# Transformer layers with attention, retention, gated recurrence and routed experts

A Trainium2 kernel in raw Bass, and a series of changes to it. Each change is traced through the code, then its result is given.

Each engine runs its own instruction stream inside one block, and semaphores are the only order between the streams. Most weights arrive by DMA in a ring of 12 slots counted by `w_full` and by `w_used` or, for the experts, `moe_used`, and PSUM banks change hands through `claim`, `full`, `release` and `freed` over `bank_full` and `bank_free`. The vector and scalar engines reuse regions of `big`, `tmp` and `sm` from layer to layer, with `link` or a counted semaphore where one engine overwrites bytes that it has just read or written. The last layer's experts take `nblk` blocks of 64 token slots, the first begun before a loop over the others: the tensor engine gathers, multiplies by the expert weights and transposes through banks 4 to 7, which the other two engines empty, and scatters into banks 0 to 3. The last block's transposes and scatter stand after the loop.

## The inputs

The reference program's inputs, by name, type and shape:

~~~text
x: float32 [1, 256, 1024]
c: float32 [1, 1024]
ctx: float32 [1, 256, 1024]
c_ctx: float32 [1024]
mod_w: float32 [2, 1024, 6144]
mod_b: float32 [2, 6144]
norm1_g: float32 [2, 1024]
norm2_g: float32 [2, 1024]
ev_w_in: float32 [1, 1024, 3072]
ev_w_out: float32 [1, 1024, 1024]
sc_conv_w: float32 [1, 3, 512]
da_q_norm: float32 [1, 64]
da_k_norm: float32 [1, 64]
da_lq1: float32 [1, 64]
da_lk1: float32 [1, 64]
da_lq2: float32 [1, 64]
da_lk2: float32 [1, 64]
da_subln_g: float32 [1, 128]
od_w_in: float32 [1, 1024, 2048]
od_w_out: float32 [1, 1024, 1024]
pool_w: float32 [1, 4, 128, 128]
pool_scale: float32 [1, 512]
ret_decay_f: float32 [1, 4]
ret_decay_b: float32 [1, 4]
ret_gn_g: float32 [1, 128]
ffn_w_up: float32 [2, 1024, 5632]
ffn_conv_w: float32 [2, 3, 2816]
ffn_conv_b: float32 [2, 2816]
ffn_w_down: float32 [2, 2816, 1024]
c_2: float32 [1, 1024]
w_ada_2: float32 [1, 1024, 6144]
b_ada_2: float32 [1, 6144]
g_pre_mix_2: float32 [1, 1024]
g_post_mix_2: float32 [1, 1024]
w_in_2: float32 [1, 1024, 3584]
attn_norm_w_2: float32 [1, 512]
hgrn_lb_2: float32 [2, 512]
hgrn_norm_w_2: float32 [1, 512]
w_out_2: float32 [1, 1024, 1024]
g_pre_ffn_2: float32 [1, 1024]
g_post_ffn_2: float32 [1, 1024]
w_router_2: float32 [1, 1024, 32]
b_router_2: float32 [1, 32]
w_gu_2: float32 [1, 32, 1024, 2048]
b_gu_2: float32 [1, 32, 2048]
w_down_2: float32 [1, 32, 1024, 1024]
b_down_2: float32 [1, 32, 1024]
~~~

## The kernel

This version passes the check below. Parts that the changes do not touch are left out, as marked.

~~~python
from contextlib import ExitStack
import numpy as np
import concourse.bass as bass
from concourse import mybir
ALU = mybir.AluOpType
ACT = mybir.ActivationFunctionType
AX = mybir.AxisListType
F32 = mybir.dt.float32
I32 = mybir.dt.int32
P = 128
D = 1024
DC = D // P
S = 256
T2 = 512
FFN = 2816
FC = FFN // P
EPS = 1e-6
LAM0 = 0.2
NE = 32
CAP = 64
MAXB = S * 4 // CAP + NE
RING = 12
SLOT = 2048
GUC = 8
HC = 32
VEC = [("cin", 16), ("c2", 8), ("mod_b0", 48), ("mod_b1", 48), ("mod_b2", 48),
# ... lines 27 to 32 left out
TAB = [("ident", 128), ("ones", 256), ("bd64", 128), ("rot", 128), ("cos", 256), ("sin", 256),
       ("tri", 128), ("hmask", 128), ("rbase", 256), ("iota", CAP), ("bidx", MAXB + 1),
       ("hreset", 256), ("eps", 1)]
LATE = [("cnt", 512), ("neg", 512), ("invc", 1024)]
def offsets(spec):
    at, out = 0, {}
    for name, n in spec:
        out[name] = (at, n)
        at += n
    return out, at
VOFF, NV = offsets(VEC)
TOFF, NT = offsets(TAB)
# ... lines 45 to 79 left out
def program(nc, xin, vec, tab, late, brouter, mod_w, ev_w_in, ev_w_out, od_w_in, od_w_out, pool_w,
            ffn_w_up, ffn_w_down, w_ada, w_in2, w_out2, w_router, w_gu, w_down, out):
    with ExitStack() as ctx:
        def sb(name, shape, dt=F32):
            return ctx.enter_context(nc.sbuf_tensor(name, shape, dt))
        def sem(name):
            return ctx.enter_context(nc.semaphore(name))
# ... lines 87 to 89 left out
        big = sb("big", [P, 24, T2])
        tmp = sb("tmp", [P, 6, T2])
        vecs = sb("vecs", [P, NV])
        tabs = sb("tabs", [P, NT])
        modv = sb("modv", [P, 3, 48, 2])
        gsc = sb("gsc", [P, 6, DC, 2])
        cs = sb("cs", [P, 24])
        sm = sb("sm", [P, 128])
        brow = sb("brow", [1, NE])
        rows = sb("rows", [2, 2, 256])
        topi = sb("topi", [P, 8], mybir.dt.uint32)
        wr = sb("wr", [P, DC, NE])
        itab = sb("itab", [P, 3, MAXB + 1], I32)
        bank = [ctx.enter_context(nc.psum_tensor(f"bank{i}", [P, 512], F32)) for i in range(8)]
        def V(name, a=0, b=None):
            at, n = VOFF[name]
            return vecs[:, at + a:at + (n if b is None else b)]
        def V1(name, i=0):
            return V(name, i, i + 1)
        def C(name, a=0, b=None):
            at, n = TOFF[name]
            return tabs[:, at + a:at + (n if b is None else b)]
        ident, ones, bd64, rotm = C("ident"), C("ones", 0, P), C("bd64"), C("rot")
        def late_row(i):
            return xT[:, i, S:T2]
        cnt, neg, invc = [[late_row(i) for i in r] for r in (range(2), range(2, 4), range(4, 8))]
        def Qh(h):
            return big[:, h, :]
        def Kh(h):
            return big[:, 4 + h, :]
        def Vt(tt):
            return big[:, 8 + tt, :]
        def Yc(j):
            return big[:, 12 + j, :]
        def Oh(h):
            return big[:, 16 + h, :]
# ... lines 126 to 130 left out
        def G(name):
            if name not in names:
                names[name] = sem(name)
            return names[name]
# ... lines 135 to 138 left out
        def full(eng, key):
            b, n = turn[key]
            eng.wait_ge(bank_full[b], n + 1)
            return bank[b]
        def freed(eng, key):
            b, n = turn[key]
            eng.wait_ge(bank_free[b], n + 1)
        def release(ins, key):
            ins.then_inc(bank_free[turn[key][0]], 1)
        block = ctx.enter_context(nc.Block())
        def colsrc(w, c0, n=256, k0=0, k1=8):
            return (w[128 * k0:128 * k1, c0:c0 + n].rearrange("(k p) n -> p k n", p=P), (k1 - k0) * n)
        UNITS = [(h, qt) for h in range(4) for qt in range(4)]
        A2 = [(h, qt) for h in range(8) for qt in range(2)]
        NORM = [(0, 0, T2), (0, 3, T2), (1, 0, T2), (1, 3, S), (2, 0, S), (2, 3, S)]
        def half(i):
            return big[:, i // 2, S * (i % 2):S * (i % 2) + S]
        RK = [big[:, 0, :], big[:, 1, :]]
        RQ = [big[:, 2, 0:S], big[:, 2, S:T2]]
        RV = [big[:, 3 + i, :] for i in range(4)]
        RG = [big[:, 7 + j // 2, S * (j % 2):S * (j % 2) + S] for j in range(4)]
        RCAT = [big[:, 9 + j // 2, S * (j % 2):S * (j % 2) + S] for j in range(8)]
        RO = [big[:, 13 + j // 2, S * (j % 2):S * (j % 2) + S] for j in range(4)]
        RD = [big[:, 15 + 2 * h:17 + 2 * h, :].rearrange("p a s -> p (a s)") for h in range(4)]
        RS = [half(30 + h) for h in range(4)]
        DISTF = tmp[:, 0:2, :].rearrange("p a s -> p (a s)")
        DISTB = tmp[:, 2:4, :].rearrange("p a s -> p (a s)")
        EXPB = tmp[:, 4:6, :].rearrange("p a s -> p (a s)")
        MASKF, MASKB = big[:, 23, :], big[:, 13, :]
        QA = [half(i) for i in range(4)]
        KA = [half(4 + i) for i in range(4)]
        VA = [big[:, 4 + i, :] for i in range(2)]
        IR = [big[:, 6 + i, :] for i in range(2)]
        QE = [half(16 + i) for i in range(4)]
        KE = [half(20 + i) for i in range(4)]
        KD = [half(24 + i) for i in range(4)]
        GR = [half(28 + i) for i in range(4)]
        CAT2 = [half(32 + i) for i in range(8)]
        OA = QA
        OR = KA
        Y2 = [half(i) for i in range(8)]
        YF = CAT2
        KDT = half(40)
        AM = half(41)
        ST = big[:, 21:23, :].rearrange("p a (n e) -> p (a n) e", e=P)
        def DECAY(h):
            return sm[:, 64 + 8 * h:72 + 8 * h]
        H2 = big[:, 0:4, :].rearrange("p a b -> p (a b)").rearrange("p (t k m) -> p t k m", t=2, k=8)
        XG = big[:, 4, :].rearrange("p (k s) -> p k s", k=8)
        GL = big[:, 5, :]
        LI = big[:, 6, :]
        SI = big[:, 7, :]
        AC = big[:, 8, :].rearrange("p (k s) -> p k s", k=8)
        YT = big[:, 9, :].rearrange("p (k s) -> p k s", k=8)
        YK = big[0:CAP, 10:12, :]
        SGT = big[0:CAP, 12, 0:S]
        SEL = big[:, 12, S:S + 128].rearrange("p (t s) -> p t s", t=2)
        SGS = big[:, 12, S + 128:S + 256].rearrange("p (t s) -> p t s", t=2)
# ... lines 197 to 209 left out
        MOE = {}
        @block.tensor
        def _(pe):
            pending = [0]
            def mm(o, l, r, start, stop, inc=None):
                ins = pe.matmul(o, l, r, start=start, stop=stop, skip_group_check=True)
                if inc is not None:
                    ins.then_inc(inc, 1)
                elif pending[0]:
                    ins.then_inc(w_used, 1)
                    pending[0] -= 1
                return ins
            def claim(key, b=None):
                if b is None:
                    b = ringbank[0] % 4
                    ringbank[0] += 1
                turn[key] = (b, turns[b])
                if turns[b]:
                    pe.wait_ge(bank_free[b], turns[b])
                turns[b] += 1
                return bank[b], bank_full[b]
            def slot(src):
                n = len(stream)
                stream.append(src)
                pe.wait_ge(w_full[n % RING], 16 * (n // RING + 1))
                return wring[:, n % RING, :]
            def done():
                pending[0] += 1
            def stat(key, mat, srcs, waits):
                bk, fl = claim(key)
                for i, s in enumerate(srcs):
                    waits(i)
                    last = i == len(srcs) - 1
                    mm(bk[:, 0:s.shape[-1]], mat, s, i == 0, last, fl if last else None)
            def norm(n):
                T = NORM[n][2]
                stat(("stat", n), ones, [hT[:, c, 0:T] for c in range(DC)],
                     lambda c: pe.wait_ge(G("x_squared"), DC * n + c + 1))
            seen = [0]
            def hwait(n, c):
                if DC * n + c + 1 > seen[0]:
                    seen[0] = DC * n + c + 1
                    pe.wait_ge(G("h_ready"), seen[0])
            def modulation(m):
                w = (mod_w[0], mod_w[1], w_ada[0])[m].rearrange("(p t) n -> p t n", t=8)
                wid = 2 if m < 2 else 1
                def turn_rows(s):
                    if s == 0:
                        claim(("mod", m), 7)
                    freed(pe, ("mr", m, s))
                    for i in range(2):
                        j = 2 * s + i
                        ins = pe.transpose(bank[7][:, wid * j:wid * j + wid],
                                           rows[0:wid, s % 2, P * i:P * i + P], C("ident")[0:wid, 0:wid])
                    if s == 23:
                        ins.then_inc(bank_full[7], 1)
                for s in range(24):
                    ws = slot((w[:, :, 256 * s:256 * s + 256], 2048)).rearrange("p (k n) -> p k n", k=8)
                    bk, fl = claim(("mr", m, s))
                    for t in range(8):
                        lhs = cs[:, 2 * t:2 * t + 2] if m < 2 else cs[:, 16 + t:17 + t]
                        mm(bk[0:wid, 0:256], lhs, ws[:, t, :], t == 0, t == 7, fl if t == 7 else None)
                    done()
                    if s:
                        turn_rows(s - 1)
                    yield
                turn_rows(23)
            def project(keys, src, n, T, wait=True, first=0, tok0=0):
                ws = slot(src).rearrange("p (k n) -> p k n", k=8)
                for cc, key in enumerate(keys):
                    bk, fl = claim(key)
                    for k in range(DC):
                        if wait:
                            hwait(n, k)
                        mm(bk[:, 0:T], ws[:, k, P * cc:P * cc + P], hT[:, k, tok0:tok0 + T],
                           k == 0, k == DC - 1, fl if k == DC - 1 else None)
                done()
# ... lines 287 to 311 left out
            def ffn(l, T):
                n = 1 + 2 * l
                norm(n)
                for jj in range(FC // 2):
                    project([("fa", l, 2 * jj + i) for i in range(2)], colsrc(ffn_w_up[l], 256 * jj), n, T)
                    project([("fb", l, 2 * jj + i) for i in range(2)], colsrc(ffn_w_up[l], FFN + 256 * jj), n, T)
                contract(("dn", l), ffn_w_down[l], [big[:, j, 0:T] for j in range(FC)], T,
                         lambda j: freed(pe, ("fb", l, j)))
# ... lines 320 to 328 left out
            def qk_stat(c):
                freed(pe, ("qk", c))
                stat(("qks", c), bd64, [tmp[:, c % 2, :]], lambda i: None)
            def qk_rot(c):
                pe.wait_ge(G("qk_norm"), c + 1)
                bk, fl = claim(("rot", c))
                mm(bk[:, 0:S], rotm, big[:, c, 0:S], True, True, fl)
# ... lines 336 to 561 left out
            def wslot(s, e):
                n = base + s
                pe.wait_ge(w_full[n % RING], e * 16 + 16 * (n // RING + 1))
                return wring[:, n % RING, :]
            def xmm(o, l, r, start, stop, inc=None):
                ins = pe.matmul(o, l, r, start=start, stop=stop, skip_group_check=True)
                if inc is not None:
                    ins.then_inc(inc, 1)
            def gather(n, b1, inc):
                pe.wait_ge(G("sel"), b1)
                pe.wait_ge(bank_free[6], n)
                for k in range(DC):
                    for tt in range(2):
                        last = k == DC - 1 and tt == 1
                        xmm(bank[6][:, CAP * k:CAP * k + CAP], H2[:, tt, k, :], SEL[:, tt, :],
                            k == 0 and tt == 0, tt == 1,
                            bank_full[6] if last else inc if (k == 0 and tt == 0) else None)
            def gate_up(ts, e, nfree, first=None, early=()):
                for t in ts:
                    ws = wslot(t, e)
                    for j in range(16):
                        bk = bank[4 + j // 8]
                        if t == 0 and j % 8 == 0:
                            pe.wait_ge(bank_free[4 + j // 8], nfree[j // 8])
                        if t == ts[-1] and j == 13:
                            for sm_, n in early:
                                pe.wait_ge(sm_, n)
                        jj = j % 8
                        inc = None
                        if t == 7 and jj == 7:
                            inc = bank_full[4 + j // 8]
                        elif t < 7 and j == 15:
                            inc = G("moe_used")
                        elif t == 0 and j == 0:
                            inc = first
                        xmm(bk[:, CAP * jj:CAP * jj + CAP], ws[:, P * j:P * j + P], XG[:, t, :],
                            t == 0 and jj == 0, t == 7, inc)
            def down(e, n7, b1):
                pe.wait_ge(G("moe_act"), b1)
                pe.wait_ge(bank_free[7], n7)
                for s in range(4):
                    ws = wslot(GUC + s, e).rearrange("p (j n) -> p j n", j=2)
                    for i in range(2):
                        for c in range(DC):
                            k = 2 * s + i
                            last = i == 1 and c == DC - 1
                            xmm(bank[7][:, CAP * c:CAP * c + CAP], ws[:, i, P * c:P * c + P], AC[:, k, :],
                                k == 0 and c == 0, k == 7,
                                (bank_full[7] if s == 3 else G("moe_used")) if last else None)
            def turn_y():
                for c in range(DC):
                    ins = pe.transpose(bank[6 + c // 4][0:CAP, P * (c % 4):P * (c % 4) + P], YT[:, c, :], ident)
                    if c % 4 == 3:
                        ins.then_inc(bank_full[6 + c // 4], 1)
            def turn_g():
                for tt in range(2):
                    ins = pe.transpose(bank[6][0:CAP, P * tt:P * tt + P], SGS[:, tt, :], ident)
                ins.then_inc(bank_full[6], 1)
            def scatter(ny6, ny7, inc=None):
                pe.wait_ge(bank_free[6], ny6)
                pe.wait_ge(bank_free[7], ny7)
                for c in range(DC):
                    xmm(bank[c // 2][:, S * (c % 2):S * (c % 2) + S],
                        YK[:, c // 4, P * (c % 4):P * (c % 4) + P], SGT, False, False, None if c < DC - 1 else inc)
            pe.wait_ge(G("tables"), 2)
            gather(t6, 1, None)
            nblk = pe.value_load(itab[0:1, 2, MAXB:MAXB + 1], min_val=NE, max_val=MAXB - 1)
            pe.wait_ge(bank_free[6], t6 + 1)
            gate_up(range(8), 0, (t4, t5))
            gather(t6 + 1, 2, G("moe_used"))
            down(0, t7, 1)
            with pe.Fori(1, nblk) as b:
                e = pe.value_load(itab[0:1, 0, bass.ds(b, 1)], min_val=0, max_val=NE - 1)
                pe.wait_ge(bank_free[6], b * 3 + (t6 - 1))
                gate_up([0], e, (b + t4, b + t5), G("moe_used"), [(bank_free[7], b * 2 + (t7 - 1))])
                turn_y()
                gate_up(range(1, 4), e, None, None, [(bank_free[6], b * 3 + t6), (G("gsel"), b)])
                turn_g()
                gate_up(range(4, 8), e, None)
                gather(b * 3 + (t6 + 1), b + 2, G("moe_used"))
                scatter(b * 3 + (t6 + 1), b * 2 + t7)
                down(e, b * 2 + t7, b + 1)
            pe.wait_ge(G("loop_end"), 2)
            turn_y()
            pe.wait_ge(G("rows_last"), 1)
            pe.wait_ge(G("gsel_last"), 1)
            turn_g()
            scatter(nblk * 3 + (t6 + 1), nblk * 2 + t7, G("moe_done"))
            for c in range(DC):
                pe.wait_ge(G("fin_sq"), c + 1)
                if c == 0:
                    pe.wait_ge(bank_free[4], nblk + t4)
                mm(bank[4][:, 0:S], ones, hT[:, c, 0:S], c == 0, c == DC - 1, G("fin_stat") if c == DC - 1 else None)
        @block.scalar
        def _(act):
            chain = [0]
            def link(ins):
                chain[0] += 1
                ins.then_inc(G("act_chain"), 1)
                act.wait_ge(G("act_chain"), chain[0])
            def A(o, i, f, **kw):
                return act.activation(o, i, f, **kw)
            def rstd(key, o, n, width):
                bk = full(act, key)
                r = A(o, bk[:, 0:width], ACT.Ln, scale=1.0 / n, bias=C("eps"))
                release(r, key)
                freed(act, key)
                return A(o, o, ACT.Exp, scale=-0.5)
            def norm(n, ready):
                m, part, T = NORM[n]
                for c in range(DC):
                    ready(c)
                    A(hT[:, c, 0:T], xT[:, c, 0:T], ACT.Square).then_inc(G("x_squared"), 1)
                rstd(("stat", n), tmp[:, 0, 0:T], D, T).then_inc(G("rstd"), 1)
                act.wait_ge(G("gsc"), m + 1)
                for c in range(DC):
                    act.wait_ge(G("x_scaled"), DC * n + c + 1)
                    for hf in range(T // S):
                        ins = A(hT[:, c, S * hf:S * hf + S], hT[:, c, S * hf:S * hf + S], ACT.Identity,
                                scale=gsc[:, n, c, hf:hf + 1], bias=modv[:, m, 8 * part + c, hf:hf + 1])
                    ins.then_inc(G("h_ready"), 1)
            def ffn(l, T):
                for j in range(FC):
                    bk = full(act, ("fa", l, j))
                    if j >= 4:
                        freed(act, ("fb", l, j - 4))
                    A(tmp[:, j % 4, 0:T], bk[:, 0:T], ACT.Identity, scale=V1(f"fcw_{l}", FC + j),
                      bias=V1(f"fcb_{l}", j)).then_inc(G("ffn_mid"), 1)
                    if j % 2:
                        for i in (j - 1, j):
                            freed(act, ("fa", l, i))
                            A(tmp[:, i % 4, 0:T], tmp[:, i % 4, 0:T], ACT.Silu).then_inc(G("ffn_silu"), 1)
            def take_rows(m, s):
                bk = full(act, ("mr", m, s))
                w = 2 if m < 2 else 1
                release(A(rows[0:w, s % 2, :], bk[0:w, 0:256], ACT.Copy), ("mr", m, s))
            act.dma_start(vecs[:, :], vec).then_inc(G("params"), 16)
            act.dma_start(tabs[:, :], tab).then_inc(G("params"), 16)
            act.dma_start(wr[:, :, :], w_router[0].rearrange("(k p) e -> p k e", p=P)).then_inc(G("params"), 16)
            act.dma_start(brow[:, :], brouter).then_inc(G("params"), 16)
            act.wait_ge(G("params"), 64)
            A(cs[:, 0:24], vecs[:, 0:24], ACT.Silu).then_inc(G("cond"), 1)
            for s in range(24):
                take_rows(0, s)
            bk = full(act, "lam")
            release(A(sm[:, 2:4], bk[:, 0:2], ACT.Exp), "lam")
            act.wait_ge(G("x_loaded"), 16)
            norm(0, lambda c: None)
            def qk_rstd(c):
                if c >= 2:
                    act.wait_ge(G("qk_norm"), c - 1)
                rstd(("qks", c), tmp[:, 2 + c % 2, :], 64, T2).then_inc(G("qk_rstd"), 1)
# ... lines 714 to 726 left out
            def exps(u):
                h, qt = UNITS[u]
                w = T2 if qt < 2 else S
                act.wait_ge(G("att_max"), u + 1)
                if u >= 2:
                    full(act, ("pt", u - 2))
                for m in range(2):
                    bk = full(act, ("s", u, m))
                    release(A(tmp[:, 2 * (u % 2) + m, 0:w], bk[:, 0:w], ACT.Exp, scale=0.125,
                              bias=sm[:, 8 + 8 * (u % 2) + m:9 + 8 * (u % 2) + m],
                              accum_out=sm[:, 10 + 8 * (u % 2) + m:11 + 8 * (u % 2) + m]), ("s", u, m))
            def copy_pt(u):
                h, qt = UNITS[u]
                w = T2 if qt < 2 else S
                bk = full(act, ("pt", u))
                if u >= 2:
                    full(act, ("o", u - 2))
                release(A(tmp[:, 4 + u % 2, 0:w], bk[:, 0:w], ACT.Copy), ("pt", u))
            def copy_o(u):
                h, qt = UNITS[u]
                bk = full(act, ("o", u))
                release(A(Oh(h)[:, P * qt:P * qt + P], bk[:, 0:P], ACT.Copy), ("o", u))
            def copy_c(pr):
                for j in (2 * pr, 2 * pr + 1):
                    bk = full(act, ("g", 1, j))
                    release(A(big[:, 20 + j, :], bk[:, :], ACT.Copy), ("g", 1, j))
            m1 = list(range(24))
            for u in range(len(UNITS) + 2):
                if u < len(UNITS):
                    exps(u)
                if u == 1:
                    copy_c(0)
                if u == 10:
                    copy_c(1)
                for _ in range(1 + (u % 2)):
                    if m1:
                        take_rows(1, m1.pop(0))
                if 1 <= u <= len(UNITS):
                    copy_pt(u - 1)
                if u >= 2:
                    copy_o(u - 2)
            freed(act, ("o", len(UNITS) - 1))
            full(act, ("g", 0, 3))
# ... lines 770 to 790 left out
            for h in range(4):
                if h:
                    act.wait_ge(G("rd_done"), h)
                A(RD[h], DISTF, ACT.Exp, scale=sm[:, 24 + h:25 + h])
                A(EXPB, DISTB, ACT.Exp, scale=sm[:, 28 + h:29 + h]).then_inc(G("decays"), 1)
            for j in range(4):
                bk = full(act, ("rg", j))
                release(A(RG[j], bk[:, 0:S], ACT.Silu), ("rg", j))
            for s in range(4):
                take_rows(2, s)
            for g in range(4):
                bk = full(act, ("rp", g))
                release(A(RCAT[g], bk[:, 0:S], ACT.Copy), ("rp", g))
            for h in range(4):
                for s in range(4 * h + 4, 4 * h + 8):
                    take_rows(2, s)
                bk = full(act, ("ro", h))
                A(RO[h], bk[:, 0:S], ACT.Copy)
                release(A(hT[:, h, 0:S], bk[:, 0:S], ACT.Square), ("ro", h))
            for s in range(20, 24):
                take_rows(2, s)
            for h in range(4):
                rstd(("ros", h), RS[h], P, S).then_inc(G("ro_rstd"), 1)
            norm(3, lambda c: freed(act, ("wo1", c)))
            ffn(1, S)
            act.wait_ge(G("lb_diff"), 1)
            A(sm[:, 32:36], sm[:, 32:36], ACT.Sigmoid).then_inc(G("lb"), 1)
# ... lines 818 to 827 left out
            for tag, dst in (("va", VA), ("ir", IR)):
                for s in range(2):
                    for tt in range(2):
                        bk = full(act, (tag, s, tt))
                        release(A(dst[tt][:, 256 * s:256 * s + 256], bk[:, 0:256], ACT.Copy), (tag, s, tt))
            for h in range(4):
                act.wait_ge(G("forget"), h + 1)
                A(CAT2[h], KD[h], ACT.Ln).then_inc(G("log_f"), 1)
            for h in range(4):
                act.wait_ge(G("scanned"), h + 1)
                A(CAT2[h], CAT2[4 + h], ACT.Exp)
                A(DECAY(h), CAT2[4 + h].rearrange("p (n c) -> p n c", c=HC)[:, :, HC - 1], ACT.Exp)
                link(A(KD[h], KD[h], ACT.Exp))
                A(CAT2[4 + h], CAT2[4 + h], ACT.Exp, scale=-1.0).then_inc(G("exp_b"), 1)
            def a_exp(u):
                h, qt = A2[u]
                w = P * (qt + 1)
                act.wait_ge(G("a_max"), u + 1)
                A(tmp[:, u % 2, 0:w], tmp[:, u % 2, 0:w], ACT.Exp,
                  bias=sm[:, 9 + 4 * (u % 2):10 + 4 * (u % 2)]).then_inc(G("a_exp"), 1)
            def a_copy(u):
# ... lines 849 to 897 left out
            for tt in range(2):
                act.wait_ge(G("neg_top"), tt + 1)
                A(rt[:, 32 * tt:32 * tt + 32], lg[:, tt, :], ACT.Exp, bias=sm[:, 104 + tt:105 + tt]).then_inc(G("gate_exp"), 1)
            t6 = MOE["turns"][6]
            def take_x(n):
                act.wait_ge(bank_full[6], n)
                A(XG, bank[6][:, :].rearrange("p (k s) -> p k s", k=8), ACT.Copy).then_inc(bank_free[6], 1)
            def sig(b1):
                act.wait_ge(G("glu_in"), b1)
                A(SI, GL, ACT.Sigmoid, scale=1.702).then_inc(G("glu_sig"), 1)
            def take_y(n):
                act.wait_ge(bank_full[6], n)
                A(YK[:, 0, :], bank[6][0:CAP, :], ACT.Copy).then_inc(bank_free[6], 1)
            def take_g(n):
                act.wait_ge(bank_full[6], n)
                A(SGT, bank[6][0:CAP, 0:S], ACT.Copy).then_inc(bank_free[6], 1)
            act.wait_ge(G("tables"), 2)
            nblk = act.value_load(itab[0:1, 2, MAXB:MAXB + 1], min_val=NE, max_val=MAXB - 1)
            take_x(t6 + 1)
            sig(1)
            take_x(t6 + 2)
            with act.Fori(1, nblk) as b:
                take_y(b * 3 + t6)
                take_g(b * 3 + (t6 + 1))
                sig(b + 1)
                take_x(b * 3 + (t6 + 2))
            A(sm[:, 126:127], sm[:, 32:33], ACT.Copy).then_inc(G("loop_end"), 1)
            take_y(nblk * 3 + t6)
            A(sm[:, 126:127], sm[:, 32:33], ACT.Copy).then_inc(G("rows_last"), 1)
            take_g(nblk * 3 + (t6 + 1))
            act.wait_ge(G("moe_done"), 1)
            for c in range(DC):
                A(YF[c], bank[c // 2][:, S * (c % 2):S * (c % 2) + S], ACT.Copy)
                A(hT[:, c, 0:S], bank[c // 2][:, S * (c % 2):S * (c % 2) + S], ACT.Square).then_inc(G("fin_sq"), 1)
            act.wait_ge(G("fin_stat"), 1)
            link(A(tmp[:, 0, 0:S], bank[4][:, 0:S], ACT.Ln, scale=1.0 / D, bias=C("eps")))
            A(tmp[:, 0, 0:S], tmp[:, 0, 0:S], ACT.Exp, scale=-0.5).then_inc(G("fin_rstd"), 1)
        @block.vector
        def _(dve):
            chain = [0]
            v = dve
            def link(ins):
                chain[0] += 1
                ins.then_inc(G("dve_chain"), 1)
                dve.wait_ge(G("dve_chain"), chain[0])
            def TT(o, a, b, op):
                return v.tensor_tensor(o, a, b, op)
            def TS(o, a, s1, s2, op0, op1=None):
                return v.tensor_scalar(o, a, s1, s2, op0, op1) if op1 is not None else v.tensor_scalar(o, a, s1, None, op0)
            def STT(o, a, s1, b, op0, op1):
                return v.scalar_tensor_tensor(o, a, s1, b, op0, op1)
            MUL, ADD, SUB = ALU.mult, ALU.add, ALU.subtract
            def modulation(m):
                w = 2 if m < 2 else 1
                key = ("mod", m)
                bk = full(dve, key)
                release(TT(modv[:, m, :, 0:w], bk[:, 0:48 * w].rearrange("p (j w) -> p j w", w=w),
                           V(f"mod_b{m}").unsqueeze(2).to_broadcast([P, 48, w]), ADD), key)
                freed(dve, key)
                gains = (("n1_0", "n2_0"), ("n1_1", "n2_1"), ("gpm", "gpf"))[m]
                for i in range(2):
                    ins = STT(gsc[:, 2 * m + i, :, 0:w], modv[:, m, 24 * i + 8:24 * i + 16, 0:w], 1.0,
                              V(gains[i]).unsqueeze(2).to_broadcast([P, DC, w]), ADD, MUL)
                ins.then_inc(G("gsc"), 1)
            def norm(n):
                T = NORM[n][2]
                dve.wait_ge(G("rstd"), n + 1)
                for c in range(DC):
                    TT(hT[:, c, 0:T], xT[:, c, 0:T], tmp[:, 0, 0:T], MUL).then_inc(G("x_scaled"), 1)
            def residual(tag, m, part, T):
                for c in range(DC):
# ... lines 969 to 973 left out
            def seg(ap, T):
                return ap[:, 0:T].rearrange("p (g s) -> p g s", s=S)
            def ffn(l, T):
                for j in range(FC):
                    t = seg(tmp[:, j % 4, :], T)
                    bk = seg(full(dve, ("fa", l, j)), T)
                    dve.wait_ge(G("ffn_mid"), FC * l + j + 1)
                    link(STT(t[:, :, 1:S], bk[:, :, 0:S - 1], V1(f"fcw_{l}", j), t[:, :, 1:S], MUL, ADD))
                    release(STT(t[:, :, 0:S - 1], bk[:, :, 1:S], V1(f"fcw_{l}", 2 * FC + j), t[:, :, 0:S - 1],
                                MUL, ADD), ("fa", l, j))
                    if j % 2:
                        for i in (j - 1, j):
                            bk = full(dve, ("fb", l, i))
                            dve.wait_ge(G("ffn_silu"), FC * l + i + 1)
                            release(TT(big[:, i, 0:T], tmp[:, i % 4, 0:T], bk[:, 0:T], MUL), ("fb", l, i))
                residual(("dn", l), l, 5, T)
# ... lines 990 to 997 left out
            def qk_norm(c):
                dve.wait_ge(G("qk_rstd"), c + 1)
                STT(big[:, c, :], big[:, c, :], V("qg") if c < 4 else V("kg"), tmp[:, 2 + c % 2, :],
                    MUL, MUL).then_inc(G("qk_norm"), 1)
            def turn_pairs(x, t, key):
                bk = full(dve, key)
                release(TT(t, bk[:, 0:S], C("sin"), MUL), key)
                link(TT(x, x, C("cos"), MUL))
                return TT(x, x, t, ADD)
# ... lines 1007 to 1058 left out
                link(STT(Oh(h), Oh(h), V("subln"), tmp[:, h, :], MUL, MUL))
                TS(Oh(h), Oh(h), 1.0 - LAM0, None, MUL).then_inc(G("o_normed"), 1)
            residual("wo0", 0, 2, T2)
            norm(1)
            ffn(0, T2)
            norm(2)
            dve.wait_ge(G("x_scaled"), 3 * DC)
            for kt in range(2):
                s_ = slice(S * kt, S * kt + S)
                TS(DISTF[:, s_], C("rbase"), -128.0 * kt, 0.0, ADD, ALU.max)
                TS(MASKF[:, s_], C("rbase"), -128.0 * kt, 0.0, ADD, ALU.is_ge)
                TS(MASKB[:, s_], C("rbase"), -128.0 * kt, 0.0, ADD, ALU.is_le)
                link(TS(DISTB[:, s_], C("rbase"), -1.0, 128.0 * kt, MUL, ADD))
# ... lines 1072 to 1075 left out
            ins.then_inc(G("dist"), 1)
            for h in range(4):
                dve.wait_ge(G("decays"), h + 1)
                TT(RD[h][:, 0:T2], RD[h][:, 0:T2], MASKF, MUL)
                link(TT(EXPB[:, 0:T2], EXPB[:, 0:T2], MASKB, MUL))
                TT(RD[h], RD[h], EXPB, ADD).then_inc(G("rd_done"), 1)
            dve.wait_ge(G("rd_done"), 4)
            for i in range(4):
                x = RK[i][:, 0:S] if i < 2 else RQ[i - 2]
                turn_pairs(x, EXPB[:, S * i:S * i + S], ("rrot", i)).then_inc(G("r_rope"), 1)
            for u in range(8):
                bk = full(dve, ("ra", u))
                if u == 0:
                    dve.wait_ge(G("rd_done"), 4)
                if u >= 4:
                    full(dve, ("ro", (u - 4) // 2))
# ... lines 1092 to 1117 left out
            for h in range(4):
                freed(dve, ("frg", h))
                TS(KD[h], KE[h], sm[:, 36 + h:37 + h], sm[:, 32 + h:33 + h], MUL, ADD).then_inc(G("forget"), 1)
            dve.wait_ge(G("forget"), 4)
            for h in range(4):
                TS(KE[h], KD[h], -1.0, 1.0, MUL, ADD)
            for h in range(4):
                dve.wait_ge(G("log_f"), h + 1)
                link(v.tensor_tensor_scan(CAT2[4 + h], C("hreset"), CAT2[h], 0.0, MUL, ADD))
                b3 = CAT2[4 + h].rearrange("p (n c) -> p n c", c=HC)
                TT(KD[h].rearrange("p (n c) -> p n c", c=HC), b3[:, :, HC - 1:HC].to_broadcast([P, S // HC, HC]), b3,
                   SUB).then_inc(G("scanned"), 1)
            def gates(h):
                dve.wait_ge(G("exp_b"), h + 1)
                freed(dve, ("qr", h))
                TT(QE[h], QE[h], CAT2[h], MUL)
                link(TT(KD[h], KE[h], KD[h], MUL))
                link(TT(KE[h], KE[h], CAT2[4 + h], MUL))
                TS(sm[:, 120:121], sm[:, 32:33], 1.0, None, MUL).then_inc(G("g_ready"), 1)
            def a_max(u):
                h, qt = A2[u]
                w = P * (qt + 1)
                o = 8 + 4 * (u % 2)
                bk = full(dve, ("as", u))
                if u >= 2:
                    full(dve, ("apt", u - 2))
                release(STT(tmp[:, u % 2, 0:w], bk[:, 0:w], 0.125, neg[qt][:, 0:w], MUL, ADD), ("as", u))
                freed(dve, ("as", u))
                link(v.tensor_reduce(sm[:, o:o + 1], tmp[:, u % 2, 0:w], AX.X, ALU.max))
                TS(sm[:, o + 1:o + 2], sm[:, o:o + 1], -1.0, None, MUL).then_inc(G("a_max"), 1)
# ... lines 1148 to 1194 left out
            def post(gain, part, rs, ys, sig):
                for c in range(DC):
                    link(STT(ys[c], ys[c], V1(gain, c), rs, MUL, MUL))
                    STT(xT[:, c, 0:S], ys[c], modv[:, 2, 8 * part + c, 0:1], xT[:, c, 0:S], MUL, ADD).then_inc(sig, 1)
# ... lines 1199 to 1255 left out
            t4, t5, t6, t7 = MOE["turns"][4:8]
            def select(e, b, before):
                if before is not None:
                    dve.wait_ge(bank_full[6], before)
                for tt in range(2):
                    ins = TS(SEL[:, tt, :], C("iota"), offt[:, bass.ds(b, 1)], posn[:, tt, bass.ds(e, 1)], ADD,
                             ALU.is_equal)
                ins.then_inc(G("sel"), 1)
            def gselect(e, b, done, before, ready):
                if before is not None:
                    dve.wait_ge(bank_full[6], before)
                for tt in range(2):
                    ins = TS(SGS[:, tt, :], C("iota"), offt[:, bass.ds(b, 1)], posn[:, tt, bass.ds(e, 1)], ADD,
                             ALU.is_equal)
                ins.then_inc(G("gsel_raw"), 1)
                dve.wait_ge(G("gsel_raw"), done)
                for tt in range(2):
                    ins = TS(SGS[:, tt, :], SGS[:, tt, :], gate[:, tt, bass.ds(e, 1)], None, MUL)
                ins.then_inc(ready, 1)
            g3 = GL.rearrange("p (j s) -> p j s", s=CAP)
            l3 = LI.rearrange("p (j s) -> p j s", s=CAP)
            def activate(e, f4, f5, b5):
                dve.wait_ge(bank_full[4], f4)
                TT(g3, bank[4][:, :].rearrange("p (j s) -> p j s", s=CAP),
                   V("bgu")[:, bass.ds(e * 16, 8)].unsqueeze(2).to_broadcast([P, 8, CAP]), ADD).then_inc(bank_free[4], 1)
                dve.wait_ge(bank_free[4], f4)
                TS(GL, GL, 7.0, None, ALU.min).then_inc(G("glu_in"), 1)
                dve.wait_ge(bank_full[5], f5)
                TT(l3, bank[5][:, :].rearrange("p (j s) -> p j s", s=CAP),
                   V("bgu")[:, bass.ds(e * 16 + 8, 8)].unsqueeze(2).to_broadcast([P, 8, CAP]), ADD).then_inc(bank_free[5], 1)
                dve.wait_ge(bank_free[5], f5)
                TS(LI, LI, 7.0, -7.0, ALU.min, ALU.max).then_inc(G("lin"), 1)
                dve.wait_ge(G("lin"), b5 * 2 + 1)
                STT(LI, LI, 1.0, GL, ADD, MUL).then_inc(G("lin"), 1)
                dve.wait_ge(G("lin"), b5 * 2 + 2)
                dve.wait_ge(G("glu_sig"), b5 + 1)
                TT(AC, l3, SI.rearrange("p (j s) -> p j s", s=CAP), MUL).then_inc(G("moe_act"), 1)
            def take_down(e, n7):
                dve.wait_ge(bank_full[7], n7)
                TT(YT, bank[7][:, :].rearrange("p (j s) -> p j s", s=CAP),
                   V("bdn")[:, bass.ds(e * 8, 8)].unsqueeze(2).to_broadcast([P, 8, CAP]), ADD).then_inc(bank_free[7], 1)
            def take_y(n7):
                dve.wait_ge(bank_full[7], n7)
                v.tensor_copy(YK[:, 1, :], bank[7][0:CAP, :]).then_inc(bank_free[7], 1)
            dve.wait_ge(G("tables"), 2)
            nblk = dve.value_load(itab[0:1, 2, MAXB:MAXB + 1], min_val=NE, max_val=MAXB - 1)
            select(0, 0, None)
            e1 = dve.value_load(itab[0:1, 0, 1:2], min_val=0, max_val=NE - 1)
            select(e1, 1, t6 + 1)
            activate(0, t4 + 1, t5 + 1, 0)
            take_down(0, t7 + 1)
            with dve.Fori(1, nblk) as b:
                ep = dve.value_load(itab[0:1, 0, bass.ds(b - 1, 1)], min_val=0, max_val=NE - 1)
                e = dve.value_load(itab[0:1, 0, bass.ds(b, 1)], min_val=0, max_val=NE - 1)
                en = dve.value_load(itab[0:1, 0, bass.ds(b + 1, 1)], min_val=0, max_val=NE - 1)
                take_y(b * 2 + t7)
                gselect(ep, b - 1, b, b * 3 + (t6 - 2), G("gsel"))
                select(en, b + 1, b * 3 + (t6 - 1))
                activate(e, b + (t4 + 1), b + (t5 + 1), b)
                take_down(e, b * 2 + (t7 + 1))
            el = dve.value_load(itab[0:1, 0, bass.ds(nblk - 1, 1)], min_val=0, max_val=NE - 1)
            TS(sm[:, 125:126], sm[:, 32:33], 1.0, None, MUL).then_inc(G("loop_end"), 1)
            take_y(nblk * 2 + t7)
            gselect(el, nblk - 1, nblk, nblk * 3 + (t6 - 2), G("gsel_last"))
            dve.wait_ge(G("fin_rstd"), 1)
            post("gqf", 5, tmp[:, 0, 0:S], YF, G("x_final"))
        @block.sync
        def _(sp):
            sp.dma_start(xT[:, :, :], xin).then_inc(G("x_loaded"), 16)
            n0 = MOE["slot0"]
            def load(n, src, w):
                sp.dma_start(wring[:, n % RING, 0:w] if len(src.shape) == 2 else
                             wring[:, n % RING, 0:w].rearrange("p (k n) -> p k n", k=src.shape[1]),
                             src).then_inc(w_full[n % RING], 16)
# ... lines 1330 to 1333 left out
            def expert(s, e):
                if s < GUC:
                    return w_gu[0, e].rearrange("(p k) n -> p k n", k=DC)[:, s, :]
                return w_down[0, e, 256 * (s - GUC):256 * (s - GUC) + 256, :].rearrange("(j p) n -> p j n", p=P)
# ... lines 1338 to 1341 left out
            with sp.Fori(1, NE) as e:
                c = sp.value_load(itab[0:1, 1, bass.ds(e - 1, 1)], min_val=0, max_val=MAXB - 2)
                for s in range(RING):
                    sp.wait_ge(G("moe_used"), c * RING + (s + 1))
                    src = (w_gu[0, bass.ds(e, 1)].rearrange("a (p k) n -> p k (a n)", k=DC)[:, s, :] if s < GUC else
                           w_down[0, bass.ds(e, 1), 256 * (s - GUC):256 * (s - GUC) + 256, :].rearrange(
# ... lines 1348 to 1353 left out
def columns(a):
    return np.asarray(a).reshape(-1, P).T
def kernel(**inputs):
# ... lines 1357 to 1359 left out
    packed = {
# ... lines 1361 to 1366 left out
        "qg": np.tile(i["da_q_norm"][0], 2)[:, None], "kg": np.tile(i["da_k_norm"][0], 2)[:, None],
        "lq1": np.tile(i["da_lq1"][0], 2)[:, None], "lk1": np.tile(i["da_lk1"][0], 2)[:, None],
        "lq2": np.tile(i["da_lq2"][0], 2)[:, None], "lk2": np.tile(i["da_lk2"][0], 2)[:, None],
        "subln": columns(i["da_subln_g"][0]), "pscale": columns(i["pool_scale"][0]),
        "decf": np.tile(i["ret_decay_f"], (P, 1)), "decb": np.tile(i["ret_decay_b"], (P, 1)),
# ... lines 1372 to 1389 left out
    args = [nc.dram_tensor("in_" + n, a.shape, mybir.dt.from_np(a.dtype), kind="ExternalInput").ap()
            for n, a in arrays.items()]
    args.append(nc.dram_tensor("out_x", (D, S), F32, kind="ExternalOutput").ap())
# ... lines 1393 to 1396 left out
~~~

## The check

Each version is built for the chip and then run in the instruction-level simulator with its race detector on. The run must end, and the outputs must be finite and agree with the reference within bounds. A version can fail by a data race (a PSUM bank conflict among them), a semaphore race, a deadlock, NaN or inf, wrong values, a read of memory that it has not written, or a refusal by the build. The simulator fills memory that was never written with NaN and refuses most reads of bytes that still belong to an earlier tile.

## Change 1, to the kernel above

~~~diff
--- before.py
+++ after.py
@@ -96,7 +96,6 @@
         cs = sb("cs", [P, 24])
         sm = sb("sm", [P, 128])
         brow = sb("brow", [1, NE])
-        rows = sb("rows", [2, 2, 256])
         topi = sb("topi", [P, 8], mybir.dt.uint32)
         wr = sb("wr", [P, DC, NE])
         itab = sb("itab", [P, 3, MAXB + 1], I32)
@@ -252,28 +251,19 @@
                     pe.wait_ge(G("h_ready"), seen[0])
             def modulation(m):
                 w = (mod_w[0], mod_w[1], w_ada[0])[m].rearrange("(p t) n -> p t n", t=8)
+                bk, fl = claim(("mod", m), 7)
                 wid = 2 if m < 2 else 1
-                def turn_rows(s):
-                    if s == 0:
-                        claim(("mod", m), 7)
-                    freed(pe, ("mr", m, s))
-                    for i in range(2):
-                        j = 2 * s + i
-                        ins = pe.transpose(bank[7][:, wid * j:wid * j + wid],
-                                           rows[0:wid, s % 2, P * i:P * i + P], C("ident")[0:wid, 0:wid])
-                    if s == 23:
-                        ins.then_inc(bank_full[7], 1)
-                for s in range(24):
-                    ws = slot((w[:, :, 256 * s:256 * s + 256], 2048)).rearrange("p (k n) -> p k n", k=8)
-                    bk, fl = claim(("mr", m, s))
+                for third in range(3):
                     for t in range(8):
-                        lhs = cs[:, 2 * t:2 * t + 2] if m < 2 else cs[:, 16 + t:17 + t]
-                        mm(bk[0:wid, 0:256], lhs, ws[:, t, :], t == 0, t == 7, fl if t == 7 else None)
-                    done()
-                    if s:
-                        turn_rows(s - 1)
-                    yield
-                turn_rows(23)
+                        ws = slot((w[:, t, 2048 * third:2048 * (third + 1)], 2048))
+                        for jj in range(16):
+                            j = 16 * third + jj
+                            rhs = cs[:, 2 * t:2 * t + 2] if m < 2 else cs[:, 16 + t:17 + t]
+                            last = third == 2 and t == 7 and jj == 15
+                            mm(bk[:, wid * j:wid * j + wid], ws[:, P * jj:P * jj + P], rhs,
+                               third == 0 and t == 0 and jj == 0, t == 7, fl if last else None)
+                        done()
+                        yield
             def project(keys, src, n, T, wait=True, first=0, tok0=0):
                 ws = slot(src).rearrange("p (k n) -> p k n", k=8)
                 for cc, key in enumerate(keys):
@@ -643,7 +633,7 @@
                 down(e, b * 2 + t7, b + 1)
             pe.wait_ge(G("loop_end"), 2)
             turn_y()
-            pe.wait_ge(G("rows_last"), 1)
+            pe.wait_ge(bank_free[6], nblk * 3 + t6)
             pe.wait_ge(G("gsel_last"), 1)
             turn_g()
             scatter(nblk * 3 + (t6 + 1), nblk * 2 + t7, G("moe_done"))
@@ -691,18 +681,12 @@
                         for i in (j - 1, j):
                             freed(act, ("fa", l, i))
                             A(tmp[:, i % 4, 0:T], tmp[:, i % 4, 0:T], ACT.Silu).then_inc(G("ffn_silu"), 1)
-            def take_rows(m, s):
-                bk = full(act, ("mr", m, s))
-                w = 2 if m < 2 else 1
-                release(A(rows[0:w, s % 2, :], bk[0:w, 0:256], ACT.Copy), ("mr", m, s))
             act.dma_start(vecs[:, :], vec).then_inc(G("params"), 16)
             act.dma_start(tabs[:, :], tab).then_inc(G("params"), 16)
             act.dma_start(wr[:, :, :], w_router[0].rearrange("(k p) e -> p k e", p=P)).then_inc(G("params"), 16)
             act.dma_start(brow[:, :], brouter).then_inc(G("params"), 16)
             act.wait_ge(G("params"), 64)
             A(cs[:, 0:24], vecs[:, 0:24], ACT.Silu).then_inc(G("cond"), 1)
-            for s in range(24):
-                take_rows(0, s)
             bk = full(act, "lam")
             release(A(sm[:, 2:4], bk[:, 0:2], ACT.Exp), "lam")
             act.wait_ge(G("x_loaded"), 16)
@@ -750,7 +734,6 @@
                 for j in (2 * pr, 2 * pr + 1):
                     bk = full(act, ("g", 1, j))
                     release(A(big[:, 20 + j, :], bk[:, :], ACT.Copy), ("g", 1, j))
-            m1 = list(range(24))
             for u in range(len(UNITS) + 2):
                 if u < len(UNITS):
                     exps(u)
@@ -758,9 +741,6 @@
                     copy_c(0)
                 if u == 10:
                     copy_c(1)
-                for _ in range(1 + (u % 2)):
-                    if m1:
-                        take_rows(1, m1.pop(0))
                 if 1 <= u <= len(UNITS):
                     copy_pt(u - 1)
                 if u >= 2:
@@ -796,19 +776,13 @@
             for j in range(4):
                 bk = full(act, ("rg", j))
                 release(A(RG[j], bk[:, 0:S], ACT.Silu), ("rg", j))
-            for s in range(4):
-                take_rows(2, s)
             for g in range(4):
                 bk = full(act, ("rp", g))
                 release(A(RCAT[g], bk[:, 0:S], ACT.Copy), ("rp", g))
             for h in range(4):
-                for s in range(4 * h + 4, 4 * h + 8):
-                    take_rows(2, s)
                 bk = full(act, ("ro", h))
                 A(RO[h], bk[:, 0:S], ACT.Copy)
                 release(A(hT[:, h, 0:S], bk[:, 0:S], ACT.Square), ("ro", h))
-            for s in range(20, 24):
-                take_rows(2, s)
             for h in range(4):
                 rstd(("ros", h), RS[h], P, S).then_inc(G("ro_rstd"), 1)
             norm(3, lambda c: freed(act, ("wo1", c)))
~~~

The change computes the modulation vectors directly as columns of bank 7, removes `rows` and `take_rows`, and makes the tail's `turn_g` follow `bank_free[6]` instead of `rows_last`. Two things are to be checked: whether every column group in bank 7 begins from a cleared state under one `start` per claim, and whether `bank_free[6]` reaches `nblk * 3 + t6` only after the tail's `take_y` has read bank 6.

In `modulation` each of the 48 groups writes its own columns, `bk[:, wid * j:wid * j + wid]`, at most 96 of the 512 in bank 7, and the 128-column stationary `ws[:, P * jj:P * jj + P]` makes every matmul write all 128 partitions. `start` is true only for `third == 0 and t == 0 and jj == 0`. The Trainium skill's page "PSUM — Partial Sum Buffer" says that such a matmul clears the written bits of the whole bank on those quadrants. Groups 1 to 47 therefore overwrite at `t` 0, and all groups add for `t` 1 to 7. `fl` sits on the last of the 384 matmuls, which complete in program order, so `full(dve, key)` sees complete sums.

Copies out of bank 6 each raise `bank_free[6]` once. From `t6`, two `take_x` calls and three copies in each of `nblk - 1` trips give `nblk * 3 + t6 - 1`. The tail's `take_y` is the next increment and brings `nblk * 3 + t6`. `turn_g` thus writes bank 6 only after that copy has completed.

Verdict: it passes the check.

Result: the version passed the check.

## Change 2, on top of change 1

~~~diff
--- before.py
+++ after.py
@@ -598,12 +598,18 @@
                             xmm(bank[7][:, CAP * c:CAP * c + CAP], ws[:, i, P * c:P * c + P], AC[:, k, :],
                                 k == 0 and c == 0, k == 7,
                                 (bank_full[7] if s == 3 else G("moe_used")) if last else None)
-            def turn_y():
+            def turn_y(n6, n7, inc=None):
+                pe.wait_ge(bank_free[6], n6)
+                pe.wait_ge(bank_free[7], n7)
                 for c in range(DC):
                     ins = pe.transpose(bank[6 + c // 4][0:CAP, P * (c % 4):P * (c % 4) + P], YT[:, c, :], ident)
                     if c % 4 == 3:
                         ins.then_inc(bank_full[6 + c // 4], 1)
-            def turn_g():
+                    elif c == 0 and inc is not None:
+                        ins.then_inc(inc, 1)
+            def turn_g(n6, b):
+                pe.wait_ge(G("gsel"), b)
+                pe.wait_ge(bank_free[6], n6)
                 for tt in range(2):
                     ins = pe.transpose(bank[6][0:CAP, P * tt:P * tt + P], SGS[:, tt, :], ident)
                 ins.then_inc(bank_full[6], 1)
@@ -623,19 +629,16 @@
             with pe.Fori(1, nblk) as b:
                 e = pe.value_load(itab[0:1, 0, bass.ds(b, 1)], min_val=0, max_val=NE - 1)
                 pe.wait_ge(bank_free[6], b * 3 + (t6 - 1))
-                gate_up([0], e, (b + t4, b + t5), G("moe_used"), [(bank_free[7], b * 2 + (t7 - 1))])
-                turn_y()
-                gate_up(range(1, 4), e, None, None, [(bank_free[6], b * 3 + t6), (G("gsel"), b)])
-                turn_g()
+                gate_up([0], e, (b + t4, b + t5), G("moe_used"))
+                turn_y(b * 3 + (t6 - 1), b * 2 + (t7 - 1))
+                gate_up(range(1, 4), e, None)
+                turn_g(b * 3 + t6, b)
                 gate_up(range(4, 8), e, None)
                 gather(b * 3 + (t6 + 1), b + 2, G("moe_used"))
                 scatter(b * 3 + (t6 + 1), b * 2 + t7)
                 down(e, b * 2 + t7, b + 1)
-            pe.wait_ge(G("loop_end"), 2)
-            turn_y()
-            pe.wait_ge(bank_free[6], nblk * 3 + t6)
-            pe.wait_ge(G("gsel_last"), 1)
-            turn_g()
+            turn_y(nblk * 3 + (t6 - 1), nblk * 2 + (t7 - 1))
+            turn_g(nblk * 3 + t6, nblk)
             scatter(nblk * 3 + (t6 + 1), nblk * 2 + t7, G("moe_done"))
             for c in range(DC):
                 pe.wait_ge(G("fin_sq"), c + 1)
@@ -811,7 +814,7 @@
                 act.wait_ge(G("scanned"), h + 1)
                 A(CAT2[h], CAT2[4 + h], ACT.Exp)
                 A(DECAY(h), CAT2[4 + h].rearrange("p (n c) -> p n c", c=HC)[:, :, HC - 1], ACT.Exp)
-                link(A(KD[h], KD[h], ACT.Exp))
+                A(KD[h], KD[h], ACT.Exp)
                 A(CAT2[4 + h], CAT2[4 + h], ACT.Exp, scale=-1.0).then_inc(G("exp_b"), 1)
             def a_exp(u):
                 h, qt = A2[u]
@@ -895,9 +898,7 @@
                 take_g(b * 3 + (t6 + 1))
                 sig(b + 1)
                 take_x(b * 3 + (t6 + 2))
-            A(sm[:, 126:127], sm[:, 32:33], ACT.Copy).then_inc(G("loop_end"), 1)
             take_y(nblk * 3 + t6)
-            A(sm[:, 126:127], sm[:, 32:33], ACT.Copy).then_inc(G("rows_last"), 1)
             take_g(nblk * 3 + (t6 + 1))
             act.wait_ge(G("moe_done"), 1)
             for c in range(DC):
@@ -1036,7 +1037,6 @@
             norm(1)
             ffn(0, T2)
             norm(2)
-            dve.wait_ge(G("x_scaled"), 3 * DC)
             for kt in range(2):
                 s_ = slice(S * kt, S * kt + S)
                 TS(DISTF[:, s_], C("rbase"), -128.0 * kt, 0.0, ADD, ALU.max)
@@ -1053,7 +1053,6 @@
                 TT(RD[h][:, 0:T2], RD[h][:, 0:T2], MASKF, MUL)
                 link(TT(EXPB[:, 0:T2], EXPB[:, 0:T2], MASKB, MUL))
                 TT(RD[h], RD[h], EXPB, ADD).then_inc(G("rd_done"), 1)
-            dve.wait_ge(G("rd_done"), 4)
             for i in range(4):
                 x = RK[i][:, 0:S] if i < 2 else RQ[i - 2]
                 turn_pairs(x, EXPB[:, S * i:S * i + S], ("rrot", i)).then_inc(G("r_rope"), 1)
@@ -1105,7 +1104,7 @@
                 dve.wait_ge(G("exp_b"), h + 1)
                 freed(dve, ("qr", h))
                 TT(QE[h], QE[h], CAT2[h], MUL)
-                link(TT(KD[h], KE[h], KD[h], MUL))
+                TT(KD[h], KE[h], KD[h], MUL)
                 link(TT(KE[h], KE[h], CAT2[4 + h], MUL))
                 TS(sm[:, 120:121], sm[:, 32:33], 1.0, None, MUL).then_inc(G("g_ready"), 1)
             def a_max(u):
@@ -1235,7 +1234,7 @@
                     ins = TS(SEL[:, tt, :], C("iota"), offt[:, bass.ds(b, 1)], posn[:, tt, bass.ds(e, 1)], ADD,
                              ALU.is_equal)
                 ins.then_inc(G("sel"), 1)
-            def gselect(e, b, done, before, ready):
+            def gselect(e, b, done, before):
                 if before is not None:
                     dve.wait_ge(bank_full[6], before)
                 for tt in range(2):
@@ -1245,7 +1244,7 @@
                 dve.wait_ge(G("gsel_raw"), done)
                 for tt in range(2):
                     ins = TS(SGS[:, tt, :], SGS[:, tt, :], gate[:, tt, bass.ds(e, 1)], None, MUL)
-                ins.then_inc(ready, 1)
+                ins.then_inc(G("gsel"), 1)
             g3 = GL.rearrange("p (j s) -> p j s", s=CAP)
             l3 = LI.rearrange("p (j s) -> p j s", s=CAP)
             def activate(e, f4, f5, b5):
@@ -1283,14 +1282,13 @@
                 e = dve.value_load(itab[0:1, 0, bass.ds(b, 1)], min_val=0, max_val=NE - 1)
                 en = dve.value_load(itab[0:1, 0, bass.ds(b + 1, 1)], min_val=0, max_val=NE - 1)
                 take_y(b * 2 + t7)
-                gselect(ep, b - 1, b, b * 3 + (t6 - 2), G("gsel"))
+                gselect(ep, b - 1, b, b * 3 + (t6 - 2))
                 select(en, b + 1, b * 3 + (t6 - 1))
                 activate(e, b + (t4 + 1), b + (t5 + 1), b)
                 take_down(e, b * 2 + (t7 + 1))
             el = dve.value_load(itab[0:1, 0, bass.ds(nblk - 1, 1)], min_val=0, max_val=NE - 1)
-            TS(sm[:, 125:126], sm[:, 32:33], 1.0, None, MUL).then_inc(G("loop_end"), 1)
             take_y(nblk * 2 + t7)
-            gselect(el, nblk - 1, nblk, nblk * 3 + (t6 - 2), G("gsel_last"))
+            gselect(el, nblk - 1, nblk, nblk * 3 + (t6 - 2))
             dve.wait_ge(G("fin_rstd"), 1)
             post("gqf", 5, tmp[:, 0, 0:S], YF, G("x_final"))
         @block.sync
~~~

The change moves the waits for `turn_y` and `turn_g` into those functions, drops `loop_end`, `rows_last` and `gsel_last`, and removes four same-engine waits. Two things are to be checked: whether the counts of `bank_free[6]`, `bank_free[7]` and `gsel` order the transposes after the loop, and whether overwrites of `DISTF`, `EXPB`, `KE[h]` and `CAT2[4 + h]` stay behind earlier reads on the same engine.

Two `take_x` calls and three copies in each of `nblk - 1` trips leave `bank_free[6]` at `nblk * 3 + (t6 - 1)`; one `take_down` and two releases a trip leave `bank_free[7]` at `nblk * 2 + (t7 - 1)`. The tail's `take_y` brings `bank_free[6]` to `nblk * 3 + t6`, and the tail's `gselect` brings `gsel` to `nblk`. The new waits ask for exactly these values, so the transposes are ordered.

`NORM[2]` is `(1, 0, T2)`, so `norm(2)` issues eight multiplies that read `tmp[:, 0, 0:T]`, 512 columns. `DISTF` starts at the same bytes, and the next vector instruction, at `kt` 0, writes its first 256 columns. With the wait for 24 `x_scaled` increments gone, the vector engine waits on no semaphore that reports those reads finished. The Trainium skill's page "VectorE: DVE Perf Modes" measures harm for an unwaited read after a write, not for this order, so the rule broken is the detector's.

The unlinked overwrite of `CAT2[4 + h]` is a further fault, met later: it stands behind `scanned`, raised further down this queue.

Verdict: it fails with a data race.

Result: the version failed with a data race.

~~~text
RaceCondition: Single-core race (core 0)
WRITE(tmp) without proper synchronization with prior op READ(tmp) which is DVE instruction #288, but this WRITE is only synchronized with DVE instructions through #280.
Prior Instruction I-6885 : DVE TensorTensor out=[dt.float32@hT_set+3584:[[4096, 128], [1, 512]]] in=[dt.float32@xT_set+3584:[[4096, 128], [1, 512]], dt.float32@tmp_set:[[3072, 128], [1, 512]]] op=AluOpType.mult  update:S[x_scaled]++1
Current Instruction I-6886 : DVE TensorScalarPtr out=[dt.float32@tmp_set:[[3072, 128], [1, 256]]] in=[dt.float32@tabs_set+1408:[[2034, 128], [1, 256]], -0, 0] op0=AluOpType.add reverse0=False op1=AluOpType.max reverse1=False apply_transpose=False is_tensor_scalar_addr=False is_scalar_tensor_tensor=False is_tensor_tensor_scan=False negate_second_output=False 
~~~

## Change 3, on top of change 1

This one passes the check and is taken as given; a later change starts from it.

~~~diff
--- before.py
+++ after.py
@@ -897,7 +897,6 @@
                 take_x(b * 3 + (t6 + 2))
             A(sm[:, 126:127], sm[:, 32:33], ACT.Copy).then_inc(G("loop_end"), 1)
             take_y(nblk * 3 + t6)
-            A(sm[:, 126:127], sm[:, 32:33], ACT.Copy).then_inc(G("rows_last"), 1)
             take_g(nblk * 3 + (t6 + 1))
             act.wait_ge(G("moe_done"), 1)
             for c in range(DC):
~~~

## Change 4, on top of change 3

~~~diff
--- before.py
+++ after.py
@@ -811,7 +811,7 @@
                 act.wait_ge(G("scanned"), h + 1)
                 A(CAT2[h], CAT2[4 + h], ACT.Exp)
                 A(DECAY(h), CAT2[4 + h].rearrange("p (n c) -> p n c", c=HC)[:, :, HC - 1], ACT.Exp)
-                link(A(KD[h], KD[h], ACT.Exp))
+                A(KD[h], KD[h], ACT.Exp)
                 A(CAT2[4 + h], CAT2[4 + h], ACT.Exp, scale=-1.0).then_inc(G("exp_b"), 1)
             def a_exp(u):
                 h, qt = A2[u]
@@ -1035,7 +1035,6 @@
             norm(1)
             ffn(0, T2)
             norm(2)
-            dve.wait_ge(G("x_scaled"), 3 * DC)
             for kt in range(2):
                 s_ = slice(S * kt, S * kt + S)
                 TS(DISTF[:, s_], C("rbase"), -128.0 * kt, 0.0, ADD, ALU.max)
@@ -1052,7 +1051,6 @@
                 TT(RD[h][:, 0:T2], RD[h][:, 0:T2], MASKF, MUL)
                 link(TT(EXPB[:, 0:T2], EXPB[:, 0:T2], MASKB, MUL))
                 TT(RD[h], RD[h], EXPB, ADD).then_inc(G("rd_done"), 1)
-            dve.wait_ge(G("rd_done"), 4)
             for i in range(4):
                 x = RK[i][:, 0:S] if i < 2 else RQ[i - 2]
                 turn_pairs(x, EXPB[:, S * i:S * i + S], ("rrot", i)).then_inc(G("r_rope"), 1)
@@ -1104,7 +1102,7 @@
                 dve.wait_ge(G("exp_b"), h + 1)
                 freed(dve, ("qr", h))
                 TT(QE[h], QE[h], CAT2[h], MUL)
-                link(TT(KD[h], KE[h], KD[h], MUL))
+                TT(KD[h], KE[h], KD[h], MUL)
                 link(TT(KE[h], KE[h], CAT2[4 + h], MUL))
                 TS(sm[:, 120:121], sm[:, 32:33], 1.0, None, MUL).then_inc(G("g_ready"), 1)
             def a_max(u):
~~~

The change removes the vector engine's waits on `x_scaled` and `rd_done` and the `link` on one `KD[h]` write in each of the scalar and vector engines. Two things are to be checked: whether the writes to `DISTF` and `EXPB` stay behind earlier reads of those bytes, and whether `CAT2[4 + h]` and `KE[h]` are overwritten only after their earlier readers, with `exp_b` and `g_ready` still covering `KD[h]`.

`norm(2)` on the vector engine waits for `rstd` at 3 and then issues eight multiplies `TT(hT[:, c, 0:T], xT[:, c, 0:T], tmp[:, 0, 0:T], MUL)` with `T` 512. `DISTF` is `tmp[:, 0:2, :]` flattened, so the next instruction, the `TS` into `DISTF[:, s_]` at `kt` 0, writes `tmp[:, 0, 0:256]`, half of what those multiplies read. They do raise `x_scaled`, to 24 after the last one, but the vector engine no longer waits for it. Sharing one queue fixes the order of issue and reports no completion, so the write races with the reads under the detector's rule. The removed wait on `rd_done` stood before the writes of `EXPB` in `turn_pairs`, which come later in the same queue.

At the second place, `A(DECAY(h), ...)` reads `CAT2[4 + h]` and two instructions later the scalar engine overwrites it with no wait between; `KE[h]` is read and then overwritten likewise on the vector engine. The overwrite of `CAT2[4 + h]` is a further fault of the same kind. The scalar engine reaches it behind `scanned`, which the vector engine raises after the `DISTF` writes, so `DISTF` is met first.

Verdict: it fails with a data race.

Result: the version failed with a data race.

~~~text
RaceCondition: Single-core race (core 0)
WRITE(tmp) without proper synchronization with prior op READ(tmp) which is DVE instruction #288, but this WRITE is only synchronized with DVE instructions through #280.
Prior Instruction I-6880 : DVE TensorTensor out=[dt.float32@hT_set+3584:[[4096, 128], [1, 512]]] in=[dt.float32@xT_set+3584:[[4096, 128], [1, 512]], dt.float32@tmp_set:[[3072, 128], [1, 512]]] op=AluOpType.mult  update:S[x_scaled]++1
Current Instruction I-6881 : DVE TensorScalarPtr out=[dt.float32@tmp_set:[[3072, 128], [1, 256]]] in=[dt.float32@tabs_set+1408:[[2034, 128], [1, 256]], -0, 0] op0=AluOpType.add reverse0=False op1=AluOpType.max reverse1=False apply_transpose=False is_tensor_scalar_addr=False is_scalar_tensor_tensor=False is_tensor_tensor_scan=False negate_second_output=False 
~~~

## Change 5, on top of change 1

~~~diff
--- before.py
+++ after.py
@@ -633,7 +633,7 @@
                 down(e, b * 2 + t7, b + 1)
             pe.wait_ge(G("loop_end"), 2)
             turn_y()
-            pe.wait_ge(bank_free[6], nblk * 3 + t6)
+            pe.wait_ge(G("rows_last"), 1)
             pe.wait_ge(G("gsel_last"), 1)
             turn_g()
             scatter(nblk * 3 + (t6 + 1), nblk * 2 + t7, G("moe_done"))
@@ -811,7 +811,7 @@
                 act.wait_ge(G("scanned"), h + 1)
                 A(CAT2[h], CAT2[4 + h], ACT.Exp)
                 A(DECAY(h), CAT2[4 + h].rearrange("p (n c) -> p n c", c=HC)[:, :, HC - 1], ACT.Exp)
-                link(A(KD[h], KD[h], ACT.Exp))
+                A(KD[h], KD[h], ACT.Exp)
                 A(CAT2[4 + h], CAT2[4 + h], ACT.Exp, scale=-1.0).then_inc(G("exp_b"), 1)
             def a_exp(u):
                 h, qt = A2[u]
@@ -1036,7 +1036,6 @@
             norm(1)
             ffn(0, T2)
             norm(2)
-            dve.wait_ge(G("x_scaled"), 3 * DC)
             for kt in range(2):
                 s_ = slice(S * kt, S * kt + S)
                 TS(DISTF[:, s_], C("rbase"), -128.0 * kt, 0.0, ADD, ALU.max)
@@ -1053,7 +1052,6 @@
                 TT(RD[h][:, 0:T2], RD[h][:, 0:T2], MASKF, MUL)
                 link(TT(EXPB[:, 0:T2], EXPB[:, 0:T2], MASKB, MUL))
                 TT(RD[h], RD[h], EXPB, ADD).then_inc(G("rd_done"), 1)
-            dve.wait_ge(G("rd_done"), 4)
             for i in range(4):
                 x = RK[i][:, 0:S] if i < 2 else RQ[i - 2]
                 turn_pairs(x, EXPB[:, S * i:S * i + S], ("rrot", i)).then_inc(G("r_rope"), 1)
@@ -1105,7 +1103,7 @@
                 dve.wait_ge(G("exp_b"), h + 1)
                 freed(dve, ("qr", h))
                 TT(QE[h], QE[h], CAT2[h], MUL)
-                link(TT(KD[h], KE[h], KD[h], MUL))
+                TT(KD[h], KE[h], KD[h], MUL)
                 link(TT(KE[h], KE[h], CAT2[4 + h], MUL))
                 TS(sm[:, 120:121], sm[:, 32:33], 1.0, None, MUL).then_inc(G("g_ready"), 1)
             def a_max(u):
~~~

The change puts the tail's wait back on `rows_last` and removes the `x_scaled` and `rd_done` waits and two `link` calls on `KD[h]`. Two things are to be checked: whether the writes to `DISTF` and `EXPB` stay behind earlier reads of those bytes, and whether `CAT2[4 + h]` and `KE[h]` are overwritten only after their earlier readers, with `exp_b` and `g_ready` still covering `KD[h]`.

`DISTF` covers `tmp[:, 0:2, :]`, 1024 columns, and its first 256 are `tmp[:, 0, 0:256]`. Those bytes hold the reciprocal root that `norm(2)` multiplies by: `NORM[2]` gives `T` 512, and for `c` 0 to 7 the vector engine reads `tmp[:, 0, 0:T]`. The only wait in that `norm` is on `rstd`, ahead of all eight reads. With the line for `3 * DC` `x_scaled` increments gone, the `TS` into `DISTF[:, s_]` at `kt` 0 follows the eighth multiply directly. The vector engine waits on no semaphore that says that the multiplies have finished reading, and issue order alone does not satisfy the race detector. The write is unordered against them. `turn_pairs` writes `EXPB` further down the queue.

In the scan part, `A(DECAY(h), ...)` reads `CAT2[4 + h]` and the `scale=-1.0` exponential overwrites it, now with no wait between; in `gates` the multiply into `KD[h]` reads `KE[h]`, which the next instruction overwrites. The overwrite of `CAT2[4 + h]` is a second fault. The scalar engine's overwrite waits for `scanned` and that of `gates` for `exp_b`, so both lie behind the `DISTF` write.

Verdict: it fails with a data race.

Result: the version failed with a data race.

~~~text
RaceCondition: Single-core race (core 0)
WRITE(tmp) without proper synchronization with prior op READ(tmp) which is DVE instruction #288, but this WRITE is only synchronized with DVE instructions through #280.
Prior Instruction I-6879 : DVE TensorTensor out=[dt.float32@hT_set+3584:[[4096, 128], [1, 512]]] in=[dt.float32@xT_set+3584:[[4096, 128], [1, 512]], dt.float32@tmp_set:[[3072, 128], [1, 512]]] op=AluOpType.mult  update:S[x_scaled]++1
Current Instruction I-6880 : DVE TensorScalarPtr out=[dt.float32@tmp_set:[[3072, 128], [1, 256]]] in=[dt.float32@tabs_set+1408:[[2034, 128], [1, 256]], -0, 0] op0=AluOpType.add reverse0=False op1=AluOpType.max reverse1=False apply_transpose=False is_tensor_scalar_addr=False is_scalar_tensor_tensor=False is_tensor_tensor_scan=False negate_second_output=False 
~~~
